# A change to a kernel

A Trainium2 kernel in raw Bass. Each change is traced through the code before it is run; then its result is given, and at the end why.

## The inputs

From the reference program:

~~~python
D_MODEL = 1024
BATCH = 1
SEQ = 256
DEPTH = 1
ATTN_HEAD_DIM = 64
ATTN_HEADS = D_MODEL // ATTN_HEAD_DIM
ATTN_KV_HEADS = ATTN_HEADS // 4
ATTN_GROUP = ATTN_HEADS // ATTN_KV_HEADS
WINDOW = 128
MLSTM_HEADS = 8
MLSTM_V_DIM = D_MODEL // MLSTM_HEADS
MLSTM_QK_DIM = MLSTM_V_DIM // 2
MLSTM_CHUNK = 64
CONV_WIDTH = 4
GATE_SOFTCAP = 15.0
D_FF = ((8 * D_MODEL // 3 + 127) // 128) * 128
FFN_RESIDUAL_WEIGHT = 0.5
NORM_EPS = 1e-6
SZ_AQ = ATTN_HEADS * ATTN_HEAD_DIM
SZ_AK = ATTN_KV_HEADS * ATTN_HEAD_DIM
SZ_AV = ATTN_KV_HEADS * ATTN_HEAD_DIM
SZ_MQ = MLSTM_HEADS * MLSTM_QK_DIM
SZ_MK = MLSTM_HEADS * MLSTM_QK_DIM
SZ_MV = MLSTM_HEADS * MLSTM_V_DIM
SZ_MO = MLSTM_HEADS * MLSTM_V_DIM
SZ_MI = MLSTM_HEADS
SZ_MF = MLSTM_HEADS
SZ_GATES = 2 * D_MODEL
F_OFFSET = SPLIT_POINTS[7]
IN_WIDTH = SPLIT_POINTS[8] + SZ_GATES
MEM_TOKENS = 256
EPS = 1e-6
GLA_HEADS = 4
GLA_DK = 64
GLA_DV = 128
GLA_GATE_RANK = 16
GLA_GATE_NORM = 16.0
GLA_CHUNK = 64
MLA_HEADS = 8
MLA_V = 64
def setup_inputs(seed=0):
    out = dict(first_inputs(seed))
    for name, value in second_inputs(seed + 1).items():
        if name != "x":
            out[name + "_2"] = value
    return out
def setup_inputs(seed=0):
    import zlib
    import numpy as np
    out = dict(_drawn_inputs(seed))
    spreads = {}
    factors = {'attn_sinks': 7.427,
     'mlstm_head_norm': 2.941,
     'norm_mix_2': 3.087,
     'gla_gate_b_2': 2.87,
     'gla_out_norm_2': 7.546,
     'mla_q_a_norm_2': 8.0,
     'mla_kv_a_norm_2': 8.0,
     'mla_q_norm_2': 8.0,
     'mla_k_norm_2': 8.0,
     'norm_xa_2': 8.0,
     'norm_mem_2': 8.0,
     'xa_q_norm_2': 8.0,
     'xa_k_norm_2': 8.0,
     'norm_ffn_2': 13.47,
     'ffn_conv_b_2': 18.749}
    for name, (base, spread) in spreads.items():
        noise = np.random.default_rng([zlib.crc32(name.encode()), seed]).standard_normal(out[name].shape)
        drawn = base * np.exp(spread * noise) if base else spread * noise
        out[name] = __import__('jax').numpy.asarray(drawn.astype(out[name].dtype))
    for name, factor in factors.items():
        out[name] = (out[name] * factor).astype(out[name].dtype)
    return out
~~~

## The kernel

This version passes the check below. Parts that the changes do not touch are left out, as marked.

~~~python
import numpy as np
import concourse.bass as bass
from concourse import mybir
from contextlib import ExitStack
P = 128
T = 256
TB = T // P
D = 1024
DC = D // P
FF = 2816
FC = FF // P
FP = FC // 2
SLAB = 11 * 256
# ... lines 14 to 21 left out
V_FFN1, V_MIX, V_FFN2, V_FINAL, V_MIX2, V_XA, V_MEM, V_FFN3 = 0, 8, 16, 24, 32, 40, 48, 56
# ... lines 23 to 40 left out
def shared_signals():
    kinds = [
        ("norm", ("hi", "lo", "sq", "ps", "ss", "sd", "rc", "sp", "rs"), (4, 4, 4, 3, 1, 1, 1, 1, 1),
# ... lines 44 to 48 left out
    for kind, signals, each, stages in kinds:
        for sig, n in zip(signals, each):
            base = 0
            for st, units in stages:
                found[f"{st}_{sig}"] = (f"{kind}_{sig}", base)
# ... lines 54 to 60 left out
    for sem, order in chains.items():
        base = 0
        for sig, n in order:
            found[sig] = (sem, base)
# ... lines 65 to 85 left out
def build(nc, A, consts, out):
    f32, f32r, i32 = mybir.dt.float32, mybir.dt.float32r, mybir.dt.int32
    ALU, ACT = mybir.AluOpType, mybir.ActivationFunctionType
    MUL, ADD, SUB, MAX, MIN = ALU.mult, ALU.add, ALU.subtract, ALU.max, ALU.min
    SLAB0, ACC0, SLABS = first_numbers()
    ctx = ExitStack()
    with ctx:
        def sb(name, shape, dt=f32, scope=ctx):
            return scope.enter_context(nc.sbuf_tensor(name, shape, dt))
        sems = {}
        def S(name):
            name = SHARED.get(name, (name, 0))[0]
            if name not in sems:
                sems[name] = ctx.enter_context(nc.semaphore("s_" + name))
            return sems[name]
        def signal(name, count):
            return S(name), SHARED.get(name, (name, 0))[1] + count
        raw = sb("raw", [P, 2, SLAB])
# ... lines 104 to 109 stand in the diff
        vec = sb("vec", [P, 256])
        std = sb("std", [P, 512])
        rstd = sb("rstd", [P, 512])
        bav = sb("bav", [P, 256])
        with ExitStack() as sc:
            bmv = sb("bmv", [P, 1024], scope=sc)
# ... lines 116 to 120 left out
        wif = sb("wif", [P, DC, 16])
        walr = sb("walr", [P, DC, 16])
# ... lines 123 to 126 left out
        root = sb("root", [P, 4])
        rcol = sb("rcol", [P, 4])
        g1raw = sb("g1raw", [8, P])
        rope_c = sb("rope_c", [P, T])
        rope_s = sb("rope_s", [P, T])
        rmx = sb("rmx", [P, 2, 4])
# ... lines 133 to 140 stand in the diff
            hh = sb("hh", [P, FC, T], f32r, scope=sc)
            hl = sb("hl", [P, FC, T], f32r, scope=sc)
            sil = sb("sil", [P, 512], scope=sc)
            hid = sb("hid", [P, 512], scope=sc)
            gpad = sb("gpad", [P, 2, T + 2], scope=sc)
            gcv = sb("gcv", [P, 512], scope=sc)
# ... lines 147 to 152 left out
        with ExitStack() as sc:
# ... lines 154 to 176 left out
            with ExitStack() as s2:
                bh = sb("bh", [P, DC, T], f32r, scope=s2)
                bl = sb("bl", [P, DC, T], f32r, scope=s2)
                ch = sb("ch", [P, DC, T], f32r, scope=s2)
                cl = sb("cl", [P, DC, T], f32r, scope=s2)
                mgb = sb("mgb", [P, 512], scope=s2)
                mgs = sb("mgs", [P, 512], scope=s2)
        with ExitStack() as sc:
# ... lines 185 to 218 left out
            with ExitStack() as s1:
                mh = sb("mh", [P, DC, T], f32r, scope=s1)
                ml = sb("ml", [P, DC, T], f32r, scope=s1)
# ... lines 222 to 228 left out
        Q = [ctx.enter_context(nc.psum_tensor(f"part{i}", [P, 512], f32)) for i in range(6)]
# ... lines 230 to 236 left out
        def col(n, lo=0, hi=P):
            return vec[lo:hi, n:n + 1]
        def pairs(t, j):
            return t[:, 2 * j:2 * j + 2, :].rearrange("p c t -> p (c t)")
        def rpair(t, j):
            return t[:, :, :].rearrange("p c t -> p (c t)")[:, bass.ds(j * 512, 512)]
        def f(ap):
            return ap.bitcast(f32)
# ... lines 245 to 250 left out
        def loaded(eng, s, i=0):
            eng.wait_ge(*signal(f"raw{s % 2}", 16 * (s // 2 + 1) + 16 * i))
        def lo_ready(eng, s, i, half):
            eng.wait_ge(*signal("w_lo", 2 * s + half + 1 + 4 * i))
        def slab_used(eng, s, i=0, half=1):
            eng.wait_ge(*signal("w_used", 2 * s + half + 1 + 4 * i))
# ... lines 257 to 278 left out
        def parts(kind, t, slot):
            r = raw[:, slot, :]
# ... lines 281 to 292 left out
        def split_hi(act, s, i=0):
            if s >= SLABS:
                return
            loaded(act, s, i)
            slot = s % 2
            if s in EXTRA:
                slab_used(act, s - 2)
                todo = parts(EXTRA[s], wh, slot)
                for n, (d, r) in enumerate(todo):
                    ins = nc.scalar.activation(d, r, ACT.Copy)
                ins.then_inc(S("w_hi"), 2)
                return
            nk, nw = shape_of(s)
            for half, (a, b) in enumerate(halves(nk)):
                if s >= 2:
                    slab_used(act, s - 2, i, half if shape_of(s - 2) == (nk, nw) and s - 2 not in EXTRA else 1)
                nc.scalar.activation(wh[:, slot, a * nw:b * nw], raw[:, slot, a * nw:b * nw],
                                     ACT.Copy).then_inc(S("w_hi"), 1)
        def split_lo(dve, s, i=0):
            if s >= SLABS:
                return
            slot = s % 2
            if s in EXTRA:
                dve.wait_ge(*signal("w_hi", 2 * s + 2))
                for (d, r), (h, _) in zip(parts(EXTRA[s], wl, slot), parts(EXTRA[s], wh, slot)):
                    ins = nc.vector.tensor_tensor(d, r, f(h), SUB)
                ins.then_inc(S("w_lo"), 2)
                return
            nk, nw = shape_of(s)
            for half, (a, b) in enumerate(halves(nk)):
                dve.wait_ge(*signal("w_hi", 2 * s + half + 1 + 4 * i))
                nc.vector.tensor_tensor(wl[:, slot, a * nw:b * nw], raw[:, slot, a * nw:b * nw],
                                        f(wh[:, slot, a * nw:b * nw]), SUB).then_inc(S("w_lo"), 1)
        block = ctx.enter_context(nc.Block())
# ... lines 327 to 333 stand in the diff
                if s >= 2:
                    sp.wait_ge(*signal("w_lo", 2 * s - 2 + 4 * i))
                nk, nw = shape_of(s)
                if kind == "pe":
                    d = raw[:, s % 2, 0:8 * 160].rearrange("p (k c) -> p k c", k=8)
                elif kind == "uq":
                    d = raw[:, s % 2, 0:1536].rearrange("p (k c) -> p k c", k=2)
                elif kind == "ukv":
                    d = raw[:, s % 2, 0:1024]
                else:
                    d = raw[:, s % 2, 0:nk * nw].rearrange("p (k c) -> p k c", k=nk)
                sp.dma_start(d, src).then_inc(S(f"raw{s % 2}"), 16)
            def many(name, w, first):
                s0, count = SLAB0[name], dict((n, c) for n, c, _ in STAGES)[name]
                def body(i):
                    for r in range(2):
                        load(s0 + r, i, w[:, :, bass.ds(first + i * 512 + r * 256, 256)])
                if count > 2:
                    with sp.Fori(0, count // 2) as i:
# ... lines 353 to 355 left out
            def gains_and_biases():
# ... lines 357 to 361 left out
                for v, name in rows:
                    n = A[name].shape[1] // P
                    todo.append((vraw[v:v + n, 0, :], A[name][0].rearrange("(c p) -> c p", p=P)))
                todo.append((vraw[V_FINAL:V_FINAL + 8, 0, :], A["final_norm"].rearrange("(c p) -> c p", p=P)))
                todo.append((vraw[V_HEAD:V_HEAD + 8, 0, :], A["mlstm_head_norm"][0]))
                b = A["b_in"][0]
                for v, lo, n in ((V_BQ, I_AQ, 10), (V_BMQK, I_MQK, 8), (V_BMO, I_MO, 8), (V_BG, I_G, 16)):
                    todo.append((vraw[v:v + n, 0, :], b[lo:lo + n * P].rearrange("(c p) -> c p", p=P)))
                for v, name in ((V_MLAQ, "mla_q_norm_2"), (V_MLAK, "mla_k_norm_2")):
                    g = A[name]
                    todo += [(vraw[v:v + 1, 0, 0:96], g), (vraw[v:v + 1, 0, 96:112], g[:, 80:96]),
                             (vraw[v:v + 1, 0, 112:128], g[:, 64:80])]
                todo.append((vraw[0:3 * FC, 1, :], A["ffn_conv_w_2"][0].rearrange("j (c p) -> (j c) p", p=P)))
                todo.append((vraw[3 * FC:4 * FC, 1, :], A["ffn_conv_b_2"][0].rearrange("(c p) -> c p", p=P)))
                todo.append((vraw[4 * FC:4 * FC + 32, 1, :], A["mlstm_conv"][0].rearrange("j (c p) -> (j c) p", p=P)))
                for d, s in todo:
                    sp.dma_start(d, s).then_inc(S("vec_in"), 16)
                assert len(todo) == VEC_LOADS
            def feed_forward(up, down, gate_w, up_w, down_w):
                g = gate_w.rearrange("(k p) c -> p k c", p=P)
# ... lines 382 to 388 stand in the diff
                with sp.Fori(1 if s0 == 0 else 0, FP) as i:
                    for r, w in ((0, g), (1, u)):
                        sp.wait_ge(*signal("w_lo", 2 * (s0 + r) - 2 + 4 * i))
                        d = raw[:, (s0 + r) % 2, 0:2048].rearrange("p (k c) -> p k c", k=8)
                        sp.dma_start(d, w[:, :, bass.ds(i * 256, 256)]).then_inc(S(f"raw{(s0 + r) % 2}"), 16)
                d = down_w.rearrange("(k p) c -> p k c", p=P)
                s0 = SLAB0[down]
                with sp.Fori(0, 4) as i:
                    for r in range(2):
                        load(s0 + r, i, d[:, 11 * r:11 * r + 11, bass.ds(i * 256, 256)])
            feed_forward("f1u", "f1d", A["ffn1_w_gate"][0], A["ffn1_w_up"][0], A["ffn1_w_down"][0])
# ... lines 400 to 405 left out
            many("pa", A["w_proj_attn"][0].rearrange("(k p) c -> p k c", p=P), 0)
            many("pm", A["w_proj_mlstm"][0].rearrange("(k p) c -> p k c", p=P), 0)
            many("wo", A["w_out"][0].rearrange("(k p) c -> p k c", p=P), 0)
            feed_forward("f2u", "f2d", A["ffn2_w_gate"][0], A["ffn2_w_up"][0], A["ffn2_w_down"][0])
            s0 = SLAB0["w2"]
            for k, c in enumerate((J_CQ, None, J_Q, J_K, J_V, J_V + 256, J_OG, J_OG + 256)):
                if k == 1:
                    load(s0 + k, 0, win2[:, :, J_CKV:J_CKV + 160], "pe")
                else:
                    load(s0 + k, 0, win2[:, :, c:c + 256])
                if k == 3:
                    sp.wait_ge(*signal("n5_ss", 1))
                    sp.dma_start(memraw[:, :, :], A["mem_2"][0].rearrange("(b p) c -> p b c", p=P)).then_inc(S("mem_in"), 16)
            kv = A["xa_w_kv_2"][0].rearrange("(k p) c -> p k c", p=P)
            load(SLAB0["uq"], 0, A["mla_w_uq_2"][0].rearrange("(k p) c -> p k c", p=P), "uq")
            load(SLAB0["xk0"], 0, kv[:, :, 0:256])
            load(SLAB0["ukv"], 0, A["mla_w_ukv_2"][0], "ukv")
            load(SLAB0["xk1"], 0, kv[:, :, 256:512])
            many("xv", kv, 512)
            many("wo2", A["w_out_2"][0].rearrange("(k p) c -> p k c", p=P), 0)
            many("xq", A["xa_w_q_2"][0].rearrange("(k p) c -> p k c", p=P), 0)
            many("xo", A["xa_w_o_2"][0].rearrange("(k p) c -> p k c", p=P), 0)
            feed_forward("f3u", "f3d", A["ffn_w_gate_2"][0], A["ffn_w_up_2"][0], A["ffn_w_down_2"][0])
            for tb in range(TB):
                sp.wait_ge(*signal("resa", tb + 1))
                sp.wait_ge(*signal("resd", tb + 1))
                sp.dma_start(out[0, tb * P:(tb + 1) * P, :], res[:, tb, :]).then_inc(S("stored"), 16)
            sp.wait_ge(*signal("stored", 16 * TB))
        @block.tensor
        def _(pe):
            mm = nc.tensor.matmul
            def normed_input(st):
                return lambda k: k % 2 == 0 and pe.wait_ge(*signal(st + "_lo", k // 2 + 1))
            def norm_sums(st):
# ... lines 440 to 445 stand in the diff
                        ins = mm(Q[0][:, T + b:T + b + 1], sq[:, 0, t], ones[:, 0:1],
                                 start=c + b == 0, stop=c == 1, skip_group_check=True)
                        if st == "n5":
                            ins = mm(Q[0][:, T + 2 + b:T + 3 + b], xn[:, c, b * P:(b + 1) * P], ones[:, 0:1],
                                     start=False, stop=c == 1, skip_group_check=True)
                ins.then_inc(S(st + "_ss"), 1)
# ... lines 452 to 463 left out
            def product(s, i, nk, n, xh, xl, k0=0, first=True, last=True, tokens=False,
                        before=None):
                o, slot = L[n % 2], s % 2
                for half, (ka, kb) in enumerate(halves(nk)):
                    lo_ready(pe, s, i, half)
                    for k in range(ka, kb):
                        if before is not None:
                            before(k)
                        for m in range(2):
                            dst = o[:, m * T:(m + 1) * T]
                            st = first and k == 0 and m == 0
                            en_ = last and k == nk - 1 and m == 1
                            if tokens:
                                c = slice(k * 256, (k + 1) * 256)
                                t = slice(m * P, (m + 1) * P)
                                xa, xb = xh[:, k0 + k, t], xl[:, k0 + k, t]
                                three = ((xa, wh[:, slot, c]), (xb, wh[:, slot, c]), (xa, wl[:, slot, c]))
                            else:
                                c = slice(k * 256 + m * P, k * 256 + (m + 1) * P)
                                xa, xb = xh[:, k0 + k, :], xl[:, k0 + k, :]
                                three = ((wh[:, slot, c], xa), (wh[:, slot, c], xb), (wl[:, slot, c], xa))
# ... lines 485 to 487 left out
            def opening(name, st, xh, xl, extra=None):
# ... lines 489 to 493 left out
                if extra is not None:
# ... lines 495 to 509 left out
            def feed_forward(up, down, st, then=None):
                s, n = SLAB0[up], ACC0[up]
                opening(up, st, ah, al)
                if then is not None:
                    then()
                with pe.Fori(1, FP) as i:
                    for r in range(2):
                        pe.wait_ge(free_sem(n + r), (n + r - 2) // 2 + 1 + i)
                        product(s + r, i, 8, n + r, ah, al)
                s, n = SLAB0[down], ACC0[down]
                for q in range(4):
                    open_acc(n + q)
                    for r in range(2):
                        if q == 0:
                            pe.wait_ge(*signal(up + "_hl", FP if r else 6))
                        product(s + 2 * q + r, 0, 11, n + q, hh, hl, k0=11 * r, first=r == 0, last=r == 1)
# ... lines 526 to 565 left out
            def head_sums(st, x, heads, bank, o0, first, rows=P):
                for j in range(heads // 2):
                    pe.wait_ge(*signal(st + "_hs", j + 1))
                    for c in range(2):
                        h = 2 * j + c
                        ins = mm(bank[0:8, o0:o0 + T], hot(h, rows), x[0:rows, j, c * T:(c + 1) * T],
                                 start=first and h == 0, stop=h == heads - 1, skip_group_check=True)
                ins.then_inc(S(st + "_ss"), 1)
            def spread(st, o0, heads, banks, wait):
                for j in range(heads // 2):
                    wait(j)
                    for c in range(2):
                        h = 2 * j + c
                        for x in (rh, rl):
                            ins = mm(banks[j % len(banks)][:, c * T:(c + 1) * T], sel(h), x[0:8, o0:o0 + T],
                                     start=c == 0 and x is rh, stop=c == 1 and x is rl, skip_group_check=True)
                    ins.then_inc(S(st + "_sp"), 1)
# ... lines 583 to 598 stand in the diff
                pe.wait_ge(*signal("g1_ok", 1))
                nc.tensor.transpose(Q[4][:, 0:VEC0], vraw[0:VEC0, 0, :], cst[0:VEC0, C_ID:C_ID + VEC0])
                nc.tensor.transpose(Q[4][:, P:P + VEC1], vraw[0:VEC1, 1, :], cst[0:VEC1, C_ID:C_ID + VEC1])\
                    .then_inc(S("vec_ps"), 1)
            feed_forward("f1u", "f1d", "n1", then=gains_in)
            opening("wq", "n2", ah, al)
            s, n = SLAB0["wq"], ACC0["wq"]
            for k in (2, 3):
                open_acc(n + k)
                product(s + k, 0, 8, n + k, ah, al)
            s, n = SLAB0["wkv"], ACC0["wkv"]
            open_acc(n)
            product(s, 0, 8, n, ah, al)
            open_acc(n + 1)
            product(s + 1, 0, 8, n + 1, ah, al, tokens=True)
            def if_products():
                pe.wait_ge(*signal("narrow", 2))
                for b in range(TB):
                    for k in range(DC):
                        ins = mm(Q[5][:, b * 16:(b + 1) * 16], xT[:, k, b * P:(b + 1) * P], wif[:, k, :],
                                 start=k == 0 and b == 0, stop=k == DC - 1, skip_group_check=True)
# ... lines 620 to 648 left out
            for m in range(MIX):
# ... lines 650 to 659 left out
                product(s + m, 0, 8, n + m, ah, al, tokens=4 <= m < 8,
# ... lines 661 to 663 left out
                elif m == 17:
# ... lines 665 to 718 left out
            for k in range(2, 8):
                open_acc(n + k)
                product(s + k, 0, 8, n + k, ah, al, tokens=k in (4, 5), before=mem_rows if k == 6 else None)
                if k == 2:
# ... lines 723 to 725 left out
                    mm(Q[3][:, T:512], ones, sq[:, 3, 0:T], start=False, stop=True, skip_group_check=True).then_inc(S("la_sum"), 1)
# ... lines 727 to 874 left out
            for b in range(TB):
                for g in range(2):
# ... lines 877 to 879 left out
                    for c in range(4):
                        ins = nc.tensor.transpose(Q[2 * b + g][:, c * P:(c + 1) * P],
                                                  xT[:, 4 * g + c, b * P:(b + 1) * P], ident)
                    ins.then_inc(S("res_ps"), 1)
        @block.scalar
        def _(act):
            A_ = nc.scalar.activation
            def norm_parts(st, g, ready, src=xT, xh=ah):
                for j in range(4):
                    ready(act, j)
                    for c in (2 * j, 2 * j + 1):
                        ins = A_(xh[:, c, :], src[:, c, :], ACT.Copy, scale=col(g + c))
                    ins.then_inc(S(st + "_hi"), 1)
                    ins = A_(sq[:, j, :], pairs(src, j), ACT.Square, scale=1.0 / 32)
                    if st == "n5":
                        for c in (2 * j, 2 * j + 1):
                            ins = A_(xn[:, c, :], src[:, c, :], ACT.Square, scale=col(V_FIN32 + c))
                    ins.then_inc(S(st + "_sq"), 1)
# ... lines 898 to 907 left out
            def stage_loop(name, nslabs, evac, st=None):
                s, n = SLAB0[name], ACC0[name]
                def body(i, last):
                    for r in range(2):
                        if last and r == 1:
                            split_hi(act, s + 2 * i + 2)
                        else:
                            split_hi(act, s + r + 1, i)
                        if st is not None and isinstance(i, int) and i + r == 0:
                            norm_root(st)
                        if evac is not None:
                            slab_used(act, s + r, i)
                            evac(i, r)
                looped(act, nslabs // 2, body, peel=st is not None and nslabs > 2)
            def feed_forward(up, down, st, conv=False, then=None):
                s, n = SLAB0[up], ACC0[up]
                def body(i, last):
                    if last:
                        split_hi(act, s + 2 * i + 2)
                    else:
                        split_hi(act, s + 2, i)
# ... lines 929 to 934 left out
                    if last:
                        split_hi(act, s + 2 * i + 3)
                    else:
                        split_hi(act, s + 3, i)
                    acc_freed(act, n + 1, i)
                    A_(rpair(hh, i), hid[:, :], ACT.Copy).then_inc(S(up + "_hh"), 1)
                    if then is not None and isinstance(i, int) and i == 0:
                        then()
                split_hi(act, s + 1)
                norm_root(st)
                looped(act, FP, body, peel=then is not None)
                s = SLAB0[down]
                for q in range(4):
                    if q > 0:
                        split_hi(act, s + 2 * q + 1)
                    split_hi(act, s + 2 * q + 2)
            def attention(st, units, prob, probT, sinks=False):
                def exps(u):
                    for h in range(4):
                        act.wait_ge(*signal(st + "_mx", 4 * u + h + 1))
                        w = units[u] * P
                        A_(prob[:, u % 2, h, 0:w], prob[:, u % 2, h, 0:w], ACT.Exp, bias=rmx[:, u % 2, h:h + 1],
                           scale=-1.0, accum_out=rsm[:, u % 2, h:h + 1]).then_inc(S(st + "_ex"), 1)
# ... lines 958 to 960 left out
                def transposed(u):
# ... lines 962 to 964 left out
                    for b in range(units[u]):
                        ins = A_(probT[:, b, :], Q[2 + b][:, :], ACT.Copy)
                    ins.then_inc(S(st + "_pt"), 1)
                return exps, transposed
            def in_turn(units, exps, transposed):
                exps(0)
                for u in range(units):
# ... lines 972 to 983 stand in the diff
                act.dma_start(dst, src).then_inc(S("small_in"), 16)
            small(bav[:, :], A["b_in"][:, I_AV:I_AV + 256].broadcast_to([P, 256]))
            small(bmv[:, :], A["b_in"][:, I_MV:I_MV + 1024].broadcast_to([P, 1024]))
            small(nsink[:, 0:16], A["attn_sinks"].broadcast_to([P, 16]))
            small(posi[:, :], A["positions_2"].broadcast_to([P, T]))
            small(wif[:, :, :], win[:, :, I_MI:I_MI + 16])
            small(walr[:, :, :], win2[:, :, J_ALR:J_ALR + 16])
            small(w2g[:, :], A["gla_gate_w2_2"][0])
            small(bif[:, 0:1], A["b_in"][0, I_MI:I_MI + 8].rearrange("(p a) -> p a", a=1))
# ... lines 993 to 998 stand in the diff
            feed_forward("f1u", "f1d", "n1", then=sines)
            norm_parts("n2", V_MIX, from_accs("f1d"))
            stage_loop("wq", 4, None, st="n2")
            stage_loop("wkv", 2, None)
            def sigmoid(m):
                name, v, dst, k = ("wmo", V_BMO, sigo, m - 8) if m < 12 else ("wg", V_BG, gate, m - 12)
                acc_freed(act, ACC0[name] + k)
                for half in range(2):
                    c = 2 * k + half
                    ins = A_(dst[:, c, :], stmp[:, k % 2, half * T:(half + 1) * T], ACT.Sigmoid, bias=col(v + c))
                ins.then_inc(S("sig"), 1)
            exps, transposed = attention("at", [1, 2] * 4, prob1, probT1, sinks=True)
            s_mix = SLAB0["wmqk"]
            for m in range(MIX):
                u, odd = divmod(m, 2)
                split_hi(act, s_mix + m + 1)
# ... lines 1015 to 1020 left out
                if m == 1:
                    act.wait_ge(*signal("if_T", 1))
                    act.wait_ge(*signal("if_b", 1))
                    A_(ti[:, 0:T], Q[4][0:8, 0:T], ACT.Tanh, bias=bif[:, 2:3], scale=1.0 / 15)
                    A_(ti[:, T:512], Q[4][0:8, T:512], ACT.Tanh, bias=bif[:, 3:4], scale=1.0 / 15).then_inc(S("if_use"), 1)
                    act.wait_ge(*signal("if_use", 1))
                    A_(lse[:, :], ti[:, T:512], ACT.Exp, scale=-15.0).then_inc(S("m_e"), 1)
                    act.wait_ge(*signal("m_e", 1))
                    A_(lse[:, :], lse[:, :], ACT.Ln, bias=1.0).then_inc(S("m_e"), 1)
                elif m == 17:
# ... lines 1031 to 1034 left out
                elif m == 18:
                    act.wait_ge(*signal("m_gm", 1))
                    A_(en[:, :], gm[:, :], ACT.Exp).then_inc(S("m_en"), 1)
            def m_weights(j):
                act.wait_ge(*signal("m_D", 4 * j + 4))
                v = wm[:, 2 * j:2 * j + 2, :]
                A_(v, v, ACT.Exp, scale=-1.0).then_inc(S("m_w"), 1)
# ... lines 1042 to 1044 left out
            for j in range(4):
                act.wait_ge(*signal("at_yo", 2 * j + 2))
                A_(pairs(ah, j), pairs(aq, j), ACT.Copy).then_inc(S("at_hi"), 1)
# ... lines 1048 to 1051 left out
            split_hi(act, s + 1)
            split_hi(act, s + 2)
            for j in range(4):
                act.wait_ge(*signal("m_nu", j + 1))
                A_(sq[:, j, :], pairs(xn, j), ACT.Square).then_inc(S("m_hs"), 1)
            split_hi(act, s + 3)
            act.wait_ge(*signal("m_v", 1))
            A_(gm[:, :], gm[:, :], ACT.Sqrt, bias=eps[0:8, :]).then_inc(S("m_sd"), 1)
            split_hi(act, s + 4)
            for j in range(4):
                act.wait_ge(*signal("mo_y", j + 1))
                A_(pairs(bh, j), pairs(xn, j), ACT.Copy).then_inc(S("mo_hi"), 1)
            s = SLAB0["pm"]
            for k in range(4):
                split_hi(act, s + k + 1)
                act.wait_ge(*signal("mg", k + 1))
                A_(pairs(ch, k), mgs[:, :], ACT.Copy).then_inc(S("mg_hi"), 1)
            stage_loop("wo", 4, None)
            norm_parts("n3", V_FFN2, from_accs("wo"))
            feed_forward("f2u", "f2d", "n3")
            norm_parts("n5", V_MIX2, from_accs("f2d"))
            s, n = SLAB0["w2"], ACC0["w2"]
            for k in range(8):
                split_hi(act, s + k + 1)
                if k == 0:
                    norm_root("n5")
                elif k == 2:
                    acc_freed(act, n)
                    A_(sq[:, 2, :], pairs(cq, 0), ACT.Square).then_inc(S("la_sq"), 1)
                    acc_freed(act, n + 1)
                    A_(sq[:, 3, 0:T], ckv[:, :], ACT.Square).then_inc(S("la_sq"), 1)
                    A_(kr[64:96, 1, :], kpe[64:96, :], ACT.Square).then_inc(S("kpe_sq"), 1)
                elif k == 3:
                    act.wait_ge(*signal("la_sum", 1))
                    A_(sq[:, 0, 0:T], Q[3][:, 0:T], ACT.Sqrt, bias=eps, scale=1.0 / 256)
                    A_(sq[:, 0, T:512], Q[3][:, T:512], ACT.Sqrt, bias=eps, scale=1.0 / P).then_inc(S("la_sd"), 1)
                elif k == 4:
                    act.wait_ge(*signal("la_n", 3))
                    A_(cqh[:, 0:2, :], cq[:, :, :], ACT.Copy).then_inc(S("la_hi"), 1)
                    A_(cqh[:, 2, :], ckv[:, :], ACT.Copy).then_inc(S("la_hi"), 1)
                elif k == 5:
# ... lines 1093 to 1095 left out
                    A_(lg[:, :], lg[:, :], ACT.Exp, scale=-1.0).then_inc(S("gl_l"), 1)
                    act.wait_ge(*signal("gl_l", 2))
                    A_(lg[:, :], lg[:, :], ACT.Ln, bias=1.0).then_inc(S("gl_l"), 1)
                elif k == 6:
# ... lines 1100 to 1102 left out
                    A_(lg[:, :], cum[:, :], ACT.Exp, scale=1.0 / 16).then_inc(S("gl_e"), 1)
                    act.wait_ge(*signal("gl_e", 1))
                    act.wait_ge(*signal("gl_d", 1))
                    A_(cum[:, :], cum[:, :], ACT.Exp, scale=-1.0 / 16).then_inc(S("gl_e"), 1)
                    A_(zg[:, :], zg[:, :], ACT.Exp, scale=-1.0 / 16).then_inc(S("gl_e"), 1)
                elif k == 7:
                    acc_freed(act, n + 6)
                    A_(pairs(sog, 0), stmp[:, 0, :], ACT.Silu).then_inc(S("sog"), 1)
            slab_used(act, s + 7)
            split_hi(act, SLAB0["xk0"])
            for j in range(4):
# ... lines 1114 to 1117 left out
                A_(sq[:, j, :], Q[2 + j][:, :], ACT.Square, scale=1.0 / 32).then_inc(S("n7_sq"), 1)
            acc_freed(act, n + 7)
            A_(pairs(sog, 1), stmp[:, 1, :], ACT.Silu).then_inc(S("sog"), 1)
# ... lines 1121 to 1128 left out
            A_(ketok[:, :, :].rearrange("p b c -> p (b c)"), Q[1][:, :], ACT.Copy).then_inc(S("gl_ketok"), 1)
            for j in range(4):
                acc_freed(act, ACC0["ukv"] + j)
                A_(xn[0:64, 2 * j:2 * j + 2, :], kh[0:64, 2 * j:2 * j + 2, :], ACT.Square).then_inc(S("mk_hs"), 1)
            norm_root("n7")
            act.wait_ge(*signal("mk_ss", 1))
            A_(r8[:, :], Q[4][0:8, :], ACT.Sqrt, bias=eps[0:8, :], scale=1.0 / 96).then_inc(S("ml_sd"), 1)
            split_hi(act, SLAB0["xv"])
            split_hi(act, SLAB0["xv"] + 1)
            for j in range(2):
                act.wait_ge(*signal("gl_or", 1))
                A_(sq[:, j, :], pairs(xn, j), ACT.Square).then_inc(S("gl_hs"), 1)
            act.wait_ge(*signal("gl_ss", 1))
            A_(gs8[:, 0:T], Q[3][0:8, 0:T], ACT.Sqrt, bias=eps[0:8, :], scale=1.0 / P).then_inc(S("gl_sd"), 1)
# ... lines 1143 to 1151 left out
            for j in range(2):
                act.wait_ge(*signal("go_y", j + 1))
                A_(pairs(ah, j), pairs(xn, j), ACT.Copy).then_inc(S("go_hi"), 1)
# ... lines 1155 to 1157 left out
            for j in range(2):
                act.wait_ge(*signal("ml_yo", 2 * j + 2))
                A_(pairs(ah, 2 + j), pairs(xn, 2 + j), ACT.Copy).then_inc(S("lo_hi"), 1)
# ... lines 1161 to 1166 left out
            for j in range(4):
                if j < 2:
                    acc_freed(act, ACC0["xq"] + j)
                A_(sq[:, j, :], pairs(xq, j), ACT.Square).then_inc(S("xx_hs"), 1)
            act.wait_ge(*signal("xx_ss", 1))
            A_(sx8[:, 0:T], Q[1][0:8, 0:T], ACT.Sqrt, bias=eps[0:8, :], scale=1.0 / P).then_inc(S("xx_sd"), 1)
            in_turn(2, *attention("xa", [2, 2], prob3, probT3))
            for j in range(2):
                act.wait_ge(*signal("xa_yo", 2))
                A_(pairs(mh, j), pairs(xn, j), ACT.Copy).then_inc(S("xo_hi"), 1)
# ... lines 1177 to 1179 left out
            for k in range(2):
                act.wait_ge(*signal("res_ps", 2 * k + 1))
                A_(res[:, k, 0:512], Q[2 * k][:, :], ACT.Copy).then_inc(S("resa"), 1)
        @block.vector
        def _(dve):
# ... lines 1185 to 1190 left out
            def row_parts(r, sig, o0=0):
                n = r.shape[1]
                link(V.tensor_copy(rh[:, o0:o0 + n], r))
                V.tensor_tensor(rl[:, o0:o0 + n], r, f(rh[:, o0:o0 + n]), SUB).then_inc(S(sig), 1)
            def norm_lows(st, g, src=xT, xh=ah, xl=al):
                for j in range(4):
                    dve.wait_ge(*signal(st + "_hi", j + 1))
                    for c in (2 * j, 2 * j + 1):
                        ins = V.scalar_tensor_tensor(xl[:, c, :], src[:, c, :], col(g + c), f(xh[:, c, :]), MUL, SUB)
                    ins.then_inc(S(st + "_lo"), 1)
# ... lines 1201 to 1220 left out
            def stage_loop(name, nslabs, evac, st=None):
                s, n = SLAB0[name], ACC0[name]
                def body(i, last):
                    for r in range(2):
# ... lines 1225 to 1228 left out
                        if st is not None and isinstance(i, int) and i + r == 0:
                            norm_factor(st)
                        evac(i, r)
                looped(dve, nslabs // 2, body, peel=st is not None and nslabs > 2)
            def feed_forward(up, down, st, conv=False, then=None):
                s, n = SLAB0[up], ACC0[up]
                def body(i, last):
# ... lines 1236 to 1251 left out
                    if last:
                        split_lo(dve, s + 2 * i + 2)
                    else:
                        split_lo(dve, s + 2, i)
# ... lines 1256 to 1258 left out
                    if last:
                        split_lo(dve, s + 2 * i + 3)
                    else:
                        split_lo(dve, s + 3, i)
                    dve.wait_ge(*signal(up + "_hh", i + 1))
                    V.tensor_tensor(rpair(hl, i), hid[:, :], f(rpair(hh, i)), SUB).then_inc(S(up + "_hl"), 1)
                    if then is not None and isinstance(i, int) and i == 0:
                        then()
                split_lo(dve, s + 1)
                norm_factor(st)
                looped(dve, FP, body, peel=then is not None)
                s, n = SLAB0[down], ACC0[down]
                for q in range(4):
                    if q > 0:
                        split_lo(dve, s + 2 * q + 1)
                    split_lo(dve, s + 2 * q + 2)
                    slab_used(dve, s + 2 * q + 1)
                    V.scalar_tensor_tensor(pairs(xT, q), L[(n + q) % 2][:, :], 1.0 if conv else 0.5, pairs(xT, q),
                                           MUL, ADD).then_inc(free_sem(n + q), 1)
            def add_to_x(name, s, n):
                def evac(i, r):
                    slab_used(dve, s + r, i)
                    V.tensor_tensor(rpair(xT, i * 2 + r), L[(n + r) % 2][:, :], rpair(xT, i * 2 + r), ADD)\
                        .then_inc(free_sem(n + r), 1)
                return evac
            def attention(st, units, prob, scale, mask, yout, sink=None):
                def maxima(u):
# ... lines 1286 to 1289 left out
                    for h in range(4):
                        V.tensor_tensor_reduce(out=prob[:, u % 2, h, 0:w], in0=Q[h % 2][:, (h // 2) * 256:(h // 2) * 256 + w],
                                               in1=mask(units[u]), scale=-scale, scalar=sink(u, h) if sink else 3.0e38,
                                               op0=ADD, op1=MIN, accum_out=rmx[:, u % 2, h:h + 1]).then_inc(S(st + "_mx"), 1)
                    if sink:
                        dve.wait_ge(*signal(st + "_mx", 4 * u + 4))
                        g = u // 2
                        V.tensor_tensor(rs2[:, u % 2, :], rmx[:, u % 2, :], nsink[:, 4 * g:4 * g + 4], SUB)\
# ... lines 1298 to 1315 left out
                    if u + 1 < units:
                        maxima(u + 1)
                    divide(u)
                    if u >= 1:
                        leave(u - 1)
                leave(units - 1)
            dve.wait_ge(*signal("ident", 16))
# ... lines 1323 to 1335 stand in the diff
                link(V.tensor_copy(vec[:, P:P + VEC1], Q[4][:, P:P + VEC1]))
                V.tensor_scalar(vec[:, V_FIN32:V_FIN32 + 8], vec[:, V_FINAL:V_FINAL + 8], 1.0 / 32, None, MUL)
                link(V.tensor_tensor(vec[:, V_MIX2:V_MIX2 + 8], vec[:, V_MIX2:V_MIX2 + 8], vec[:, V_FINAL:V_FINAL + 8], MUL))
                dve.wait_ge(*signal("small_in", 16 * SMALL_LOADS))
                for w, g in ((wif, V_MIX), (walr, V_MIX2)):
                    gc = vec[:, g:g + 8].rearrange("p (c a) -> p c a", a=1).broadcast_to([P, 8, 16])
# ... lines 1342 to 1344 left out
                R = slice(64, P)
# ... lines 1346 to 1353 left out
                link(V.tensor_scalar(turn[R, :], turn[R, :], MAGIC, None, SUB))
# ... lines 1355 to 1358 left out
                link(V.tensor_tensor(quarter[R, :], quarter[R, :], tmpr[R, :], SUB))
# ... lines 1360 to 1362 left out
            feed_forward("f1u", "f1d", "n1", then=narrow_inputs)
            norm_lows("n2", V_MIX)
# ... lines 1365 to 1367 left out
            def with_bias(name, dst, v):
                def evac(i, r):
# ... lines 1370 to 1372 left out
                    for m in range(2):
                        ins = V.tensor_scalar(dst(k)[:, m, :], dst(k)[:, m, :], col(v + 2 * k + m), None, ADD)
                    ins.then_inc(S("biased"), 1)
                return evac
            def straight(name, nslabs, evac, st=None):
                for k in range(nslabs):
                    split_lo(dve, SLAB0[name] + k + 1)
                    if k == 0 and st is not None:
# ... lines 1381 to 1384 left out
            split_lo(dve, s + 1)
            scaled_out("wkv", 0, two_t(stmp[:, 0, :]))
            acc_freed(dve, n)
            for c in range(2):
                for e in range(2):
                    for to in range(2):
                        ins = V.tensor_scalar(akd[64 * to:64 * to + 64, 2 * c + e, :],
                                              stmp[64 * e:64 * e + 64, 0, c * T:(c + 1) * T],
                                              col(V_BK + c, 64 * e, 64 * e + 64), None, ADD)
            ins.then_inc(S("keys"), 1)
            split_lo(dve, s + 2)
# ... lines 1396 to 1416 left out
            def for_sigmoid(m):
                name, k = ("wmo", m - 8) if m < 12 else ("wg", m - 12)
                if m >= 10:
                    dve.wait_ge(*signal("sig", m - 9))
                scaled_out(name, k, two_t(stmp[:, k % 2, :]))
            def conv(c):
                part = std[:, (c % 2) * T:(c % 2 + 1) * T]
                for j in range(4):
                    x, w = pad[:, c, j:j + T], col(V_MCONV + j * 8 + c)
# ... lines 1426 to 1431 left out
            def m_gates():
# ... lines 1433 to 1439 left out
                V.tensor_tensor(gm[:, :], Gc[:, :], Mx[:, :], SUB).then_inc(S("m_gm"), 1)
            def m_exponents(heads):
                for h in heads:
                    dve.wait_ge(*signal("mm_sp", h // 2 + 1))
                    for b in range(TB):
                        a = acol[:, b, h:h + 1]
                        V.tensor_scalar(wm[:, h, b * 256:b * 256 + T - b * P], Q[h // 2][:, (h % 2) * T + b * P:(h % 2) * T + T],
                                        a, a, MAX, SUB).then_inc(S("m_D"), 1)
# ... lines 1448 to 1496 left out
            dve.wait_ge(*signal("sig", 12))
# ... lines 1498 to 1501 left out
            for j in range(4):
                dve.wait_ge(*signal("m_num", 2 * j + 2))
                V.tensor_copy(pairs(xn, j), Q[j][:, :]).then_inc(S("m_nu"), 1)
# ... lines 1505 to 1531 left out
            for k in range(4):
# ... lines 1533 to 1535 left out
                V.tensor_tensor(mgb[:, :], L[n % 2][:, :], pairs(gate, 4 + k), MUL).then_inc(free_sem(n), 1)
                acc_freed(dve, n)
                V.tensor_tensor(mgs[:, :], mgb[:, :], pairs(gate, k), ADD).then_inc(S("mg"), 1)
                dve.wait_ge(*signal("mg_hi", k + 1))
                V.tensor_tensor(pairs(cl, k), mgs[:, :], f(pairs(ch, k)), SUB).then_inc(S("mg_lo"), 1)
# ... lines 1541 to 1547 left out
            for k in range(8):
# ... lines 1549 to 1554 left out
                elif k == 4:
                    dve.wait_ge(*signal("la_sd", 1))
                    link(V.reciprocal(sq[:, 1, :], sq[:, 0, :]))
                    for c in range(2):
                        V.scalar_tensor_tensor(cq[:, c, :], cq[:, c, :], col(V_QA + c), sq[:, 1, 0:T], MUL, MUL).then_inc(S("la_n"), 1)
                    V.scalar_tensor_tensor(ckv[:, :], ckv[:, :], col(V_KVA), sq[:, 1, T:512], MUL, MUL).then_inc(S("la_n"), 1)
                elif k == 5:
# ... lines 1562 to 1566 left out
                    V.tensor_tensor(cql[:, 0:2, :], cq[:, :, :], f(cqh[:, 0:2, :]), SUB).then_inc(S("la_lo"), 2)
                    V.tensor_tensor(cql[:, 2, :], ckv[:, :], f(cqh[:, 2, :]), SUB).then_inc(S("la_lo"), 1)
# ... lines 1569 to 1604 left out
            def query_out(j):
# ... lines 1606 to 1610 left out
                V.tensor_copy(pairs(qh, j), L[(n_ + j) % 2][:, :]).then_inc(free_sem(n_ + j), 1)
# ... lines 1612 to 1633 left out
            V.tensor_copy(pairs(xq, 2), L[ACC0["xk0"] % 2][:, :]).then_inc(free_sem(ACC0["xk0"]), 1)
# ... lines 1635 to 1685 left out
            for part, t, g, banks in (("mqf", qh, col(V_MLAQ), Q[1:3]), ("mkf", kh, gk1[0:96, :], (Q[4], Q[0]))):
                if part == "mkf":
                    dve.wait_ge(*signal("k_fill", 1))
                for j in range(4):
                    dve.wait_ge(*signal(part + "_sp", j + 1))
                    rows = P if part == "mqf" else 96
                    V.scalar_tensor_tensor(t[0:rows, 2 * j:2 * j + 2, :], t[0:rows, 2 * j:2 * j + 2, :], g,
                                           two_t(banks[j % 2][0:rows, :]), MUL, MUL).then_inc(S(part + "_use"), 1)
# ... lines 1694 to 1732 left out
            for j in range(2):
                dve.wait_ge(*signal("gf_sp", j + 1))
                link(V.tensor_tensor(pairs(xn, j), (Q[5], Q[4])[j][:, :], pairs(xn, j), MUL))
                V.scalar_tensor_tensor(pairs(xn, j), pairs(xn, j), col(V_GLA), pairs(sog, j), MUL, MUL).then_inc(S("go_y"), 1)
# ... lines 1737 to 1783 left out
        def _(pool):
            G = nc.gpsimd
            def norm_pairs(st):
                for j in range(1, 4):
# ... lines 1788 to 1790 left out
                    G.tensor_tensor(sq[:, 0, :], sq[:, 0, :], sq[:, j, :], ADD).then_inc(S(st + "_ps"), 1)
                    if st == "n5":
                        if j > 1:
                            pool.wait_ge(*signal("n5_ps2", j - 1))
                        G.tensor_tensor(pairs(xn, 0), pairs(xn, 0), pairs(xn, j), ADD).then_inc(S("n5_ps2"), 1)
# ... lines 1796 to 1830 left out
def kernel(**inputs):
# ... lines 1832 to 1834 left out
    arrays, A = {}, {}
    for name, a in inputs.items():
        a = np.ascontiguousarray(a)
        arrays[f"in_{name}"] = a
        A[name] = nc.dram_tensor(f"in_{name}", a.shape, mybir.dt.from_np(a.dtype), kind="ExternalInput").ap()
# ... lines 1840 to 1846 left out
~~~

## The check

Each version is built for the chip and then run in the instruction-level simulator with its race detector on. The run must end, and the outputs must be finite and agree with the reference within bounds. A version can fail by a data race, a semaphore race, a deadlock, NaN or inf, wrong values, a read of memory that it has not written, or a refusal by the build. The simulator fills memory that was never written with NaN and refuses most reads of bytes that still belong to an earlier tile.

## Change 1, to the kernel above

~~~diff
--- before.py
+++ after.py
@@ -104,6 +104,8 @@
         wh = sb("wh", [P, 2, SLAB], f32r)
         wl = sb("wl", [P, 2, SLAB], f32r)
         xT = sb("xT", [P, DC, T])
+        ah = sb("ah", [P, DC, T], f32r)
+        al = sb("al", [P, DC, T], f32r)
         xn = sb("xn", [P, DC, T])
         sq = sb("sq", [P, 4, 512])
         cst = sb("cst", [P, C_ALL])
@@ -133,8 +135,6 @@
         rsm = sb("rsm", [P, 2, 4])
         rs2 = sb("rs2", [P, 2, 4])
         rin = sb("rin", [P, 2, 4])
-        ah = sb("ah", [P, DC, T], f32r)
-        al = sb("al", [P, DC, T], f32r)
         with ExitStack() as sc:
             xraw = sb("xraw", [P, TB, D], scope=sc)
         with ExitStack() as sc:
@@ -327,7 +327,20 @@
         @block.sync
         def _(sp):
             sp.dma_start(cst[:, 0:256], consts[:, 0:256]).then_inc(S("ident"), 16)
-            sp.dma_start(xraw[:, :, :], A["x"][0].rearrange("(b p) c -> p b c", p=P)).then_inc(S("x_in"), 16)
+            gate_cols = A["ffn1_w_gate"][0].rearrange("(k p) c -> p k c", p=P)
+            x_rows = A["x"][0].rearrange("(b p) c -> p b c", p=P)
+            def x_quarter(j):
+                sp.dma_start(xraw[:, :, j * 256:(j + 1) * 256], x_rows[:, :, j * 256:(j + 1) * 256])\
+                    .then_inc(S(f"x_in{j}"), 16)
+            def first_half(h, sig):
+                sp.dma_start(raw[:, 0, h * 1024:(h + 1) * 1024].rearrange("p (k c) -> p k c", k=4),
+                             gate_cols[:, 4 * h:4 * h + 4, 0:256]).then_inc(S(sig), 16)
+            x_quarter(0)
+            x_quarter(1)
+            first_half(0, "first")
+            x_quarter(2)
+            x_quarter(3)
+            first_half(1, "raw0")
             win = A["w_in"][0].rearrange("(k p) c -> p k c", p=P)
             win2 = A["w_in_2"][0].rearrange("(k p) c -> p k c", p=P)
             def load(s, i, src, kind=None):
@@ -382,7 +395,6 @@
                 u = up_w.rearrange("(k p) c -> p k c", p=P)
                 s0 = SLAB0[up]
                 if s0 == 0:
-                    load(0, 0, g[:, :, 0:256])
                     load(1, 0, u[:, :, 0:256])
                     sp.dma_start(cst[:, 256:C_ALL], consts[:, 256:C_ALL]).then_inc(S("consts"), 16)
                     gains_and_biases()
@@ -440,6 +452,8 @@
                 pe.wait_ge(*signal(st + "_ps", 3))
                 if st == "n5":
                     pe.wait_ge(*signal("n5_ps2", 3))
+                elif st == "n1":
+                    pe.wait_ge(*signal("x_ok", 1))
                 for c in range(2):
                     for b in range(TB):
                         t = slice(c * T + b * P, c * T + (b + 1) * P)
@@ -583,16 +597,17 @@
             pe.wait_ge(*signal("ident", 16))
             pe.wait_ge(*signal("g1_in", 16))
             nc.tensor.transpose(Q[4][:, 0:8], g1raw[0:8, :], cst[0:8, C_ID:C_ID + 8]).then_inc(S("g1_ps"), 1)
-            pe.wait_ge(*signal("x_in", 16))
-            def transpose_in(src, st, banks=Q[0:4]):
+            def transpose_in(src, st, banks=Q[0:4], arrived=None):
                 for j in range(4):
+                    if arrived is not None:
+                        pe.wait_ge(*signal(f"{arrived}{j}", 16))
                     for c in range(2):
                         for b in range(TB):
                             o = (c * TB + b) * P
                             k = 2 * j + c
                             ins = nc.tensor.transpose(banks[j][:, o:o + P], src[:, b, k * P:(k + 1) * P], ident)
                     ins.then_inc(S(st), 1)
-            transpose_in(xraw, "x_ps")
+            transpose_in(xraw, "x_ps", arrived="x_in")
             def gains_in():
                 pe.wait_ge(*signal("consts", 16))
                 pe.wait_ge(*signal("vec_in", 16 * VEC_LOADS))
@@ -972,12 +987,27 @@
                     if u + 1 < units:
                         exps(u + 1)
                     transposed(u)
-            def x_ready(e, j):
-                e.wait_ge(*signal("x_ok", j + 1))
+            def first_hi(half):
+                if half == 0:
+                    act.wait_ge(*signal("first", 16))
+                else:
+                    loaded(act, 0)
+                c = slice(half * 1024, (half + 1) * 1024)
+                A_(wh[:, 0, c], raw[:, 0, c], ACT.Copy).then_inc(S("w_hi"), 1)
             act.dma_start(g1raw[:, :], A["ffn1_norm"][0].rearrange("(c p) -> c p", p=P)).then_inc(S("g1_in"), 16)
-            split_hi(act, 0)
             act.wait_ge(*signal("g1_ok", 1))
-            norm_parts("n1", V_FFN1, x_ready)
+            for j in range(4):
+                act.wait_ge(*signal("x_ps", j + 1))
+                for c in range(2):
+                    ins = A_(ah[:, 2 * j + c, :], Q[j][:, c * T:(c + 1) * T], ACT.Copy, scale=col(V_FFN1 + 2 * j + c))
+                ins.then_inc(S("n1_hi"), 1)
+                if j % 2 == 1:
+                    first_hi(j // 2)
+            for j in range(4):
+                act.wait_ge(*signal("n1_lo", j + 1))
+                A_(sq[:, j, :], Q[j][:, :], ACT.Square, scale=1.0 / 32).then_inc(S("n1_sq"), 1)
+                if j == 0:
+                    A_(pairs(xT, 0), Q[0][:, :], ACT.Copy).then_inc(S("x_ok"), 1)
             win = A["w_in"][0].rearrange("(k p) c -> p k c", p=P)
             win2 = A["w_in_2"][0].rearrange("(k p) c -> p k c", p=P)
             def small(dst, src):
@@ -993,6 +1023,8 @@
             small(bif[:, 1:2], A["b_in"][0, I_MI + 8:I_MI + 16].rearrange("(p a) -> p a", a=1))
             act.wait_ge(*signal("consts", 16))
             def sines():
+                for j in range(1, 4):
+                    A_(pairs(xT, j), Q[j][:, :], ACT.Copy).then_inc(S("x_ok"), 1)
                 act.wait_ge(*signal("angles", 1))
                 A_(rope_c[64:P, :], rope_c[64:P, :], ACT.Sin)
                 A_(rope_s[64:P, :], rope_s[64:P, :], ACT.Sin).then_inc(S("sines"), 1)
@@ -1323,13 +1355,19 @@
             V.tensor_copy(idr[:, :], cst[0:8, C_ID:C_ID + 8]).then_inc(S("idr"), 1)
             dve.wait_ge(*signal("g1_ps", 1))
             V.tensor_copy(vec[:, 0:8], Q[4][:, 0:8]).then_inc(S("g1_ok"), 1)
+            dve.wait_ge(*signal("g1_ok", 1))
+            def first_lo(half):
+                dve.wait_ge(*signal("w_hi", half + 1))
+                c = slice(half * 1024, (half + 1) * 1024)
+                V.tensor_tensor(wl[:, 0, c], raw[:, 0, c], f(wh[:, 0, c]), SUB).then_inc(S("w_lo"), 1)
             for j in range(4):
-                dve.wait_ge(*signal("x_ps", j + 1))
-                V.tensor_copy(pairs(xT, j), Q[j][:, :]).then_inc(S("x_ok"), 1)
-            dve.wait_ge(*signal("g1_ok", 1))
-            dve.wait_ge(*signal("x_ok", 4))
-            split_lo(dve, 0)
-            norm_lows("n1", V_FFN1)
+                dve.wait_ge(*signal("n1_hi", j + 1))
+                for c in range(2):
+                    k = 2 * j + c
+                    ins = V.scalar_tensor_tensor(al[:, k, :], Q[j][:, c * T:(c + 1) * T], col(V_FFN1 + k), f(ah[:, k, :]), MUL, SUB)
+                ins.then_inc(S("n1_lo"), 1)
+                if j % 2 == 1:
+                    first_lo(j // 2)
             def narrow_inputs():
                 dve.wait_ge(*signal("vec_ps", 1))
                 V.tensor_copy(vec[:, 8:VEC0], Q[4][:, 8:VEC0])
~~~

### Trace

1. The diff in order.
- `ah`, `al` ([P, 8, 256] f32r, 8 KiB per partition each) are allocated after `xT` rather than after `rin`.
- SP: `xraw` arrives in four column quarters on `x_in0..3`. Slab 0 arrives as two halves, on `first` and on `raw0`. The `load(0, 0, ...)` call goes.
- PE: `norm_sums("n1")` gains `x_ok >= 1`. `transpose_in` waits per quarter.
- ACT: `first_hi` replaces `split_hi(act, 0)`. `n1_hi` and `n1_sq` read Q[0..3] directly. ACT now writes `xT`, pair 0 early and pairs 1 to 3 inside `sines`.
- DVE: the `xT` copies, `split_lo(dve, 0)` and `norm_lows("n1")` go. `first_lo` and Q-reading `n1_lo` instructions come in.

2. Space. The same 16 KiB is allocated in the same outer scope, so the total is unchanged. `xraw` opens after everything persistent in both versions, so its start and its overlay with `hh` stay as they were. The tensors between move up together by 16 KiB. The inner scope of `bmv` moves along with what follows it; only an overlay that reached as far as the old `ah` would change. Lines 116 to 120 are left out, but the printed tensors after it (`wif`, `walr`, `g1raw`, the two ropes) already occupy 3.5 KiB, plus the omitted ones.

3. Does quarter j hold what transpose j reads? Quarter j is columns 256j to 256j+255 for both b. Transpose j reads k = 2j and 2j+1, that is columns 256j to 256j+255. For j=0 this is 0..255 and for j=3 it is 768..1023. Each quarter has its own semaphore and a wait for the full 16, so no partial DMA count can be mistaken for another's. The DMA page warns of shared in-flight semaphores; none is shared here.

4. Slab 0 halves. The destination `raw[:, 0, h*1024:(h+1)*1024]` viewed as 4 by 256 gives k = 4h..4h+3 at k*256, which is the old layout. `first` reaches 16 for half 0 and `raw0` reaches 16 for half 1. `loaded(act, 0)` asks for `raw0 >= 16`. Later slab 2 adds another 16, as before, so `raw0` counts are preserved.
The loop with i=1 reloads slot 0 after `w_lo >= 2*0 - 2 + 4 = 2`. DVE makes that 2 only after `w_hi` 1 and 2, which ACT makes only after `first` and `raw0`. Both DMA writes, both ACT reads and both DVE reads therefore precede the reload.

5. Counts. `w_hi` rises twice and `w_lo` twice, as slab 0 needs. `n1_hi`, `n1_lo` and `n1_sq` rise four times each, matching the (4, 4, 4, ...) list. `x_ok` rises once plus three times. Whether `x_in` or `x_ok` had an entry in the chain table is in left-out lines 54 to 60. Net four more semaphores are created; the total cannot be formed from the printed code.

6. Can the new order stall? ACT runs hi0, hi1, first_hi(0), hi2, hi3, first_hi(1), then squares. DVE runs lo0, lo1, first_lo(0), lo2, lo3, first_lo(1). lo0 needs hi0, first_lo(0) needs `w_hi` 1, and first_lo(1) needs `w_hi` 2. Square 0 needs `n1_lo` 1, which DVE supplies without needing any square. SP issues these six DMAs before any `w_lo` wait. `g1_ok` needs the ACT-issued `g1raw` DMA and the identity, both ahead of everything. No circle appears.

7. PSUM banks. Each Q tensor is [P, 512] f32, one bank. Could ACT and DVE meet in one? ACT hi j reads Q[j] first; DVE lo j waits `n1_hi >= j+1`; ACT square j waits `n1_lo >= j+1`. During lo0, ACT may be in Q[1]. During lo3, ACT may be in square 0, 1 or 2, on Q[0..2], but square 3 needs lo3 complete. The copy of Q[0] to `xT` follows square 0, after DVE has left Q[0]. PE transposes for j+1 write a different bank from the one whose `x_ps` has been signalled.

8. Q[0] is written again by `norm_sums("n1")` at columns 256 and 257. That waits `n1_ps >= 3`, which follows the squares, and `x_ok >= 1`, which follows the `xT` copy from Q[0]. `x_ok` has one incrementing engine, so which increment meets the wait is fixed.

9. Q[1..3] must survive until `sines`. Printed writers before it: `gains_in` writes Q[4], products write L[0] and L[1], and the sums write Q[0]. The bank used by the norm's spread is in lines 452 to 463, left out. Only Q[0] has a printed use in that stage, and it is exactly the bank the new wait protects. After the loop, PE passes `f1u_hl >= 11`, which comes behind DVE and ACT work later than `sines`, so later writers of Q[1..3] are ordered.

10. Who reads `xT` late? DVE lost its own `x_ok >= 4` path. The first printed reader is the f1d evacuation, `pairs(xT, q)` as input and output. DVE in trip i=1 waits `f1u_hh >= 2`. ACT makes the second `hh` increment after the peeled trip 0, whose `then()` runs `sines` with its three copies. The ScalarE queue is strict FIFO per the Trainium skill's PSUM page, and the increments are attached to engine instructions, so `hh` 2 follows the copies. Trip 5 and the last, i=10, ask only for more. Pair 0 was written earlier still.

11. Does `sines` now block something? The copies need nothing new. They precede the `angles` wait, and DVE reaches `narrow_inputs` after `f1u_hh >= 1`, which ACT gave before `then()`.

12. Operands. DVE `scalar_tensor_tensor` has in0 in PSUM and in1 in SBUF (`f(ah)`), so it stays within one PSUM tensor input. ACT reads PSUM in fp32 with a `[P,1]` scale. `col(V_FFN1+k)` covers vec 0..7, written by DVE; both engines wait `g1_ok >= 1`, the DVE on its own write too, which the Vector page's same-engine warning demands. `narrow_inputs` writes vec from 8 on, leaving those columns alone.

13. Values. hi = f32r(x*g) and lo = x*g - hi from the same fp32 transpose, with Square still scaled by 1/32. Slices `c*T:(c+1)*T` of Q[j] match chunk 2j+c, since `o = (c*TB+b)*P`. `xraw` is overlaid by `hh`, whose first write follows norm and product work that stands behind all four `x_ps`.

14. Weighing: no printed line shows a fault. The riskiest access is the late ACT write of `xT` pairs 1 to 3 from Q[1..3] against the f1d read-modify-write; `dve.wait_ge(*signal(up + "_hh", i + 1))` at i=1 closes it. What remains is the omitted chain table, the semaphore total and the spread's bank. The forecast is that the version passes.

Verdict before the run: it passes the check (chance of passing: 80 in 100).

### Result

The version passed the check. It also gave the right result on a Trainium2 chip.

## Why change 1 passed

A near version failed with a data race:

~~~text
PsumBankConflict: PSUM bank conflict (core 0): PE WRITE(part0) and the earlier Activation READ(part0) both use PSUM bank 2, partitions 0-31, and nothing orders them: the earlier instruction is Activation instruction #16 and engine PE is only synchronized with Activation instructions through #15.
Prior Instruction I-6488 : ACT Activation out=[dt.float32@xT_set:[[2048, 128], [1, 512]]] in=[dt.float32@part0_set:[[512, 128], [1, 512]], 0, 1, 0] func=ActivationFunctionType.Copy  update:S[s_x_ok]++1
[cut]
~~~

From that version to this one:

~~~diff
--- before.py
+++ after.py
@@ -453,4 +453,6 @@
                 if st == "n5":
                     pe.wait_ge(*signal("n5_ps2", 3))
+                elif st == "n1":
+                    pe.wait_ge(*signal("x_ok", 1))
                 for c in range(2):
                     for b in range(TB):
@@ -1005,6 +1007,6 @@
                 act.wait_ge(*signal("n1_lo", j + 1))
                 A_(sq[:, j, :], Q[j][:, :], ACT.Square, scale=1.0 / 32).then_inc(S("n1_sq"), 1)
-            for j in range(4):
-                A_(pairs(xT, j), Q[j][:, :], ACT.Copy).then_inc(S("x_ok"), 1)
+                if j == 0:
+                    A_(pairs(xT, 0), Q[0][:, :], ACT.Copy).then_inc(S("x_ok"), 1)
             win = A["w_in"][0].rearrange("(k p) c -> p k c", p=P)
             win2 = A["w_in_2"][0].rearrange("(k p) c -> p k c", p=P)
@@ -1022,4 +1024,6 @@
             act.wait_ge(*signal("consts", 16))
             def sines():
+                for j in range(1, 4):
+                    A_(pairs(xT, j), Q[j][:, :], ACT.Copy).then_inc(S("x_ok"), 1)
                 act.wait_ge(*signal("angles", 1))
                 A_(rope_c[64:P, :], rope_c[64:P, :], ACT.Sin)
~~~

The likeliest place to break was Q[0]. `norm_sums` writes it again (`Q[0][:, T + b:T + b + 1]`), while this change makes ACT read Q[0] for `A_(pairs(xT, 0), Q[0][:, :], ACT.Copy)`. The PSUM page forbids a TensorE write and a ScalarE read of one bank and quadrant without order, even at different columns.

In the near version all four `xT` copies stood after the four squares. PE waited only for `n1_ps` 3, which reaches back to the last square. The message says so: PE was synchronized with Activation through #15, and #16, the Q[0] copy that updates `s_x_ok`, was unordered with the PE write to part0. The column sums in `norm_sums` are likely that write; the message prints no PE instruction.

The passing version adds `pe.wait_ge(*signal("x_ok", 1))` for `n1`. It also places the copy right after square 0. ACT is strict FIFO, so square 3, and therefore `n1_ps` 3, now comes after the copy. Likely either edit alone would order this pair; not run.

Copies 1 to 3 read Q[1..3] later, inside `sines`. The f1d update of `xT` is kept behind them by the DVE wait `up + "_hh", i + 1` at i=1, since ACT makes that second increment after the peeled trip's `then()`.

The trace in hindsight. Step 8 decided it: it set the Q[0] rewrite against the pair 0 copy and closed it with `x_ok` 1, the pair the near run reports. It did not add that `n1_ps` 3 now covers the copy as well, since the copy precedes squares 1 to 3. Step 14 ranked the late `xT` pairs as riskiest; the near failure was in Q[0], which step 8 had closed. Steps 2, 5 and 9 rested on left-out lines: the overlay around `bmv`, the chain table and semaphore total, and the bank of the norm's spread. The pass settles these for the check, and the right result on the chip agrees.

To carry over. When an evacuation copy out of PSUM moves to another engine or later in its queue, check that the next TensorE write to that bank waits, directly or through another engine, on an increment attached to the copy or to a later compute instruction or drain of the copy's engine, not only on earlier reads of the bank.
